# A change to a kernel

A Trainium2 kernel in Tile. Each change is traced through the code before it is run; then its result is given, and at the end why.

## The inputs

From the reference program:

~~~python
D_MODEL = 1024
BATCH = 1
SEQ = 512
DEPTH = 2
N_MIXERS = 2
N_POOL_LAYERS = (DEPTH + 1) // 2
N_MLA_LAYERS = DEPTH // 2
POOL_WINDOWS = (2, 4, 8, 16)
N_POOL_GROUPS = len(POOL_WINDOWS)
POOL_GROUP = D_MODEL // N_POOL_GROUPS
N_HEADS = D_MODEL // 128
QK_NOPE_DIM = 128
QK_ROPE_DIM = 64
V_HEAD_DIM = 128
Q_LORA_RANK = 3 * D_MODEL // 8
KV_LORA_RANK = D_MODEL // 8
QK_HEAD_DIM = QK_NOPE_DIM + QK_ROPE_DIM
ROPE_THETA = 10000.0
Q_BLOCK = 128
D_FF = ((8 * D_MODEL // 3 + 255) // 256) * 256
RMS_EPS = 1e-6
DEPTH_2 = 1
PLE_DIM = 256
D_MIX = D_MODEL
HEAD_DIM = 64
CONV_W = D_MIX // 4
CONV_K = 3
NSA_HEADS = 6
NSA_KV_HEADS = 2
NSA_GROUP = NSA_HEADS // NSA_KV_HEADS
NSA_W = NSA_HEADS * HEAD_DIM
NSA_KV_W = NSA_KV_HEADS * HEAD_DIM
CMP_BLOCK = 32
CMP_STRIDE = 16
SLC_BLOCK = 64
SLC_TOPK = 16
WIN = 512
FORCE_SCORE = 1e4
DIL_PAIRS = ((128, 1), (512, 4), (2048, 16))
DIL_HEADS_PER_PAIR = 2
DIL_HEADS = DIL_HEADS_PER_PAIR * len(DIL_PAIRS)
DIL_BLOCK = 128
def setup_inputs(seed=0):
    out = dict(first_inputs(seed))
    for name, value in second_inputs(seed + 1).items():
        if name != "x":
            out[name + "_2"] = value
    return out
def setup_inputs(seed=0):
    import zlib
    import numpy as np
    out = dict(_drawn_inputs(seed))
    spreads = {}
    factors = {'norm_mix': 3.482,
     'norm_ffn': 3.234,
     'norm_final': 8.878,
     'pool_scale': 3.473,
     'mla_q_norm': 8.0,
     'mla_kv_norm': 8.0,
     'conv_b_2': 78.855,
     'norm_mix_2': 5.715,
     'cmp_pe_2': 25.025,
     'p_2': 8.0,
     'cmp_w1_2': 3.026,
     'w_ple_gate_2': 8.0,
     'w_ple_proj_2': 8.0}
    for name, (base, spread) in spreads.items():
        noise = np.random.default_rng([zlib.crc32(name.encode()), seed]).standard_normal(out[name].shape)
        drawn = base * np.exp(spread * noise) if base else spread * noise
        out[name] = __import__('jax').numpy.asarray(drawn.astype(out[name].dtype))
    for name, factor in factors.items():
        out[name] = (out[name] * factor).astype(out[name].dtype)
    return out
~~~

## The kernel

This version passes the check below. Parts that the changes do not touch are left out, as marked.

~~~python
import itertools
import math
from contextlib import ExitStack, contextmanager
import numpy as np
import concourse.bass as bass
import concourse.tile as tile
from concourse import mybir
F32 = mybir.dt.float32
F32R = mybir.dt.float32r
I32 = mybir.dt.int32
AF = mybir.ActivationFunctionType
OP = mybir.AluOpType
AX = mybir.AxisListType.X
PSUM = bass.MemoryType.PSUM
RAW = 4
TMP = 4
T = 512
D = 1024
KT = D // 128
DFF = 2816
EPS = 1e-6
BIG = 1.0e30
POOL_WINDOWS = (2, 4, 8, 16)
R_MIX0, R_FFN0, R_MIX1, R_FFN1 = 0, 8, 16, 24
R_FIN, R_PSC, R_MIX2, R_QN, R_KVN, R_CW, R_CB, R_PE, R_END = 32, 40, 48, 56, 59, 60, 66, 68, 100
C_AB, C_AC, C_AH, C_AZ = 0, 256, 512, 768
C_NQ, C_KC, C_VC, C_KS, C_VS, C_KW, C_VW = 1024, 1408, 1536, 1664, 1792, 1920, 2048
C_NG, C_NZ, C_DQ, C_DK, C_DV, C_DZ = 2176, 2194, 2578, 2962, 3346, 3730
PT_OFF = {0: 0, 1: 512, 3: 896, 2: 1024}
def shape_constants():
# ... lines 31 to 37 left out
    same = (p[None, :] // 32 == p[:, None] // 32) & (p[None, :] <= p[:, None])
# ... lines 39 to 45 left out
    for v in range(2):
        for g, win in enumerate(POOL_WINDOWS):
            cnt = np.minimum(o + 1 + 128 * v, win).astype(np.float32)
            pool[:, v, g] = np.where((d >= 0) & (d < win), 1.0 / cnt[None, :], 0.0)
# ... lines 50 to 53 left out
    inv = np.tile(inv.astype(np.float32), 4).reshape(128, 1)
    c["tab"] = np.concatenate([ident, cm, prev, tri, dm2, cmpm.reshape(128, 128), inv], axis=1)
    return c
def gain_table(i):
    rows = [i["norm_mix"][0], i["norm_ffn"][0], i["norm_mix"][1], i["norm_ffn"][1], i["norm_final"], i["pool_scale"][0],
            i["norm_mix_2"][0], i["mla_q_norm"][0], i["mla_kv_norm"][0], i["conv_w_2"][0], i["conv_b_2"][0], i["cmp_pe_2"][0]]
    return np.ascontiguousarray(np.concatenate([np.asarray(r).reshape(-1, 128) for r in rows]).T)
def laid_out(inputs):
    a = {n: np.asarray(inputs[n]) for n in _INS}
    a["gains"] = gain_table(a)
    a["xT"] = a["x"][0].T
    a["pT"] = a["p_2"][0, 0].T
    for n, c in shape_constants().items():
        a["c_" + n] = c
    return {n: np.ascontiguousarray(v) for n, v in a.items()}
class Build:
    def __init__(self, tc, I, out, stop=None):
        self.tc, self.nc, self.I, self.out, self.stop = tc, tc.nc, I, out, stop
    def run(self):
        with ExitStack() as ctx:
# ... lines 74 to 76 left out
            first = ctx.enter_context(ExitStack())
            first.enter_context(self.banks_of("first", mm=6, t=2))
            with self.phase("p0"):
                self.pool_layer()
            if self.stop == "pool":
                return self.dump()
            with self.phase("rope"):
                self.outer = self.sb
                with self.phase("f0"):
                    self.ffn(0, R_MIX1, self.rope_tables)
                if self.stop == "ffn0":
                    return self.dump()
                self.mla(first)
            if self.stop == "mla":
                return self.dump()
            with self.phase("f1", mm=6, t=2):
                self.ffn(1, R_END)
            with self.phase("b2"):
                self.block2()
            with self.phase("tail", mm=4, s=2, t=2):
                self.tail()
    def dump(self):
        for m in range(KT):
            self.nc.sync.dma_start(self.out[m * 128:(m + 1) * 128, :], self.x[m])
    def storage(self):
        e = lambda name: self.stack_.enter_context(self.tc.tile_pool(name=name, bufs=1))
        self.cp = e("cp")
        self.xp = e("xp")
        self.ap = e("ap")
        self.wp = e("wp")
        self.sp = e("sp")
    @contextmanager
    def phase(self, name, **banks):
        with ExitStack() as c:
            old = self.sb, self.banks, self.ps
            self.sb = c.enter_context(self.tc.tile_pool(name=name, bufs=1, reuse_waits="tile"))
            if banks:
                c.enter_context(self.banks_of(name, **banks))
            yield
            self.sb, self.banks, self.ps = old
    @contextmanager
    def banks_of(self, name, **banks):
        old = self.banks, self.ps
        with self.tc.tile_pool(name=name + "ps", bufs=1, space=PSUM, reuse_waits="tile") as ps:
            self.banks, self.ps = banks, ps
            yield
            self.banks, self.ps = old
    sb = ps = banks = None
    acc = {}
    def g(self, tag, bufs=1, dt=F32, shape=(128, 512), name=None, pool=None):
        return (pool or self.sb).tile(list(shape), dt, name=name or tag, tag=tag, bufs=bufs)
    def small(self, name, n=1, bufs=2):
        return self.sp.tile([128, n], F32, name=name, tag=f"{name}{n}", bufs=bufs)
    def bank(self, tag, name):
        return self.ps.tile([128, 512], F32, name=name, tag=tag, bufs=self.banks[tag])
    def weight(self, loads, name, n=1024, eng=None):
        nc = self.nc
        raw = self.wp.tile([128, n], F32, name=name + "_raw", tag="raw", bufs=RAW)
        for view, src in loads:
            nc.sync.dma_start(view(raw), src)
        hi = self.wp.tile([128, n], F32R, name=name + "_hi", tag="whi", bufs=4)
        lo = self.wp.tile([128, n], F32R, name=name + "_lo", tag="wlo", bufs=4)
        nc.scalar.copy(hi, raw)
        (eng or nc.vector).tensor_tensor(lo, raw, hi.bitcast(F32), op=OP.subtract)
        return hi, lo
    def wcols(self, w, r0, nk, c0, nc_, name, eng=None):
        src = w[r0:r0 + nk * 128, c0:c0 + nc_].rearrange("(k p) c -> p k c", p=128)
        v = lambda t: t.rearrange("p (k c) -> p k c", k=nk)
        hi, lo = self.weight([(v, src)], name, nk * nc_, eng)
        return v(hi), v(lo)
    def mm3(self, ps, w, x, start, stop):
        mm = self.nc.tensor.matmul
        mm(ps, w[0], x[0], start=start, stop=False)
        mm(ps, w[0], x[1], start=False, stop=False)
        mm(ps, w[1], x[0], start=False, stop=stop)
    def split(self, src, pair, gain=None):
        nc = self.nc
        hi, lo = pair
        if gain is None:
            nc.scalar.copy(hi, src)
            nc.vector.tensor_tensor(lo, src, hi.bitcast(F32), op=OP.subtract)
        else:
            nc.scalar.activation(hi, src, AF.Copy, scale=gain)
            nc.vector.scalar_tensor_tensor(lo, src, gain, hi.bitcast(F32), op0=OP.mult, op1=OP.subtract)
        return hi, lo
    def pair(self, tag, bufs=1):
        return self.g(tag + "h", bufs, F32R), self.g(tag + "l", bufs, F32R)
    def act_pair(self, m):
        hi = self.ap.tile([128, 512], F32R, name=f"ahi{m}", tag="ahi", bufs=8)
        lo = self.ap.tile([128, 512], F32R, name=f"alo{m}", tag="alo", bufs=8)
        return hi, lo
    def gain(self, row, m=0):
        return self.gt[:, row + m:row + m + 1]
    def constants(self):
        nc, I = self.nc, self.I
        c = lambda shape, name, dt=F32: self.cp.tile(list(shape), dt, name=name)
# ... lines 173 to 181 left out
        self.x = [self.xp.tile([128, 512], F32, name=f"x{m}") for m in range(KT)]
        self.rbc = c([128, 512], "rbc")
    def late_constants(self):
        nc, I = self.nc, self.I
        c = lambda shape, name, dt=F32: self.cp.tile(list(shape), dt, name=name)
        tab = c([128, 1153], "tab")
        nc.sync.dma_start(tab, I["c_tab"])
        self.ident = tab[:, 0:128]
        self.cm = tab[:, 128:640]
        self.dm0 = tab[:, 640:896]
        self.dm2 = tab[:, 896:1024]
        self.cmpm = tab[:, 1024:1152].rearrange("p (b n) -> p b n", b=4)
        self.inv = tab[:, 1152:1153]
    def column_sums(self, ssq, name, t=None, ones=None):
        nc = self.nc
        t = self.bank("t", name + "_ps") if t is None else t
        for c in range(4):
            nc.tensor.matmul(t[:, c:c + 1], ssq[:, c * 128:(c + 1) * 128], self.ones if ones is None else ones, start=True, stop=True)
        return t[:, :4]
    def rstd(self, sums, n, name):
        nc = self.nc
        v = self.small(f"{name}_v", sums.shape[-1])
        nc.vector.tensor_scalar(v, sums, 1.0 / n, EPS, op0=OP.mult, op1=OP.add)
        return self.rsqrt(v, name), v
    def rsqrt(self, v, name):
        nc = self.nc
        y, e = (self.small(f"{name}_{q}", v.shape[-1]) for q in "ye")
        nc.scalar.activation(y, v, AF.Sqrt)
        nc.vector.reciprocal(y, y)
        nc.vector.tensor_tensor(e, y, v, op=OP.mult)
        nc.vector.scalar_tensor_tensor(e, e, -0.5, y, op0=OP.mult, op1=OP.mult)
        nc.vector.scalar_tensor_tensor(y, e, 1.5, y, op0=OP.add, op1=OP.mult)
        return y
    def spread_bank(self, cols, t):
        for c in range(4):
            self.nc.tensor.transpose(t[:, c * 128:(c + 1) * 128], cols[:, c:c + 1].to_broadcast([128, 128]), self.ident)
    def spread(self, cols, out):
        t = self.bank("t", "spread_ps")
        self.spread_bank(cols, t)
        self.nc.vector.tensor_copy(out, t)
        return out
    def accumulate(self, acc, sq):
        if acc is None:
            return sq
        self.nc.vector.tensor_tensor(acc, acc, sq, op=OP.add)
        return acc
    def boundary(self, m, row):
        if m == 0:
            self.acts = []
        self.acts.append(self.split(self.x[m], self.act_pair(m), self.gain(row, m)))
    def squares(self, m, tmp, row=None, eng=None):
        if m == 0:
            self.acc[row] = tmp()
        sq = tmp() if m else self.acc[row]
        if row is None:
            self.nc.scalar.activation(sq, self.x[m], AF.Square)
        else:
            self.nc.scalar.activation(sq, self.x[m], AF.Square, scale=self.gain(row, m))
        if m:
            (eng or self.nc.vector).tensor_tensor(self.acc[row], self.acc[row], sq, op=OP.add)
    def boundary_end(self, t=None):
        rcol, self.vcol = self.rstd(self.column_sums(self.acc[None], "bsum", t), D, "brstd")
        self.spread(rcol, self.rbc)
    def pool_layer(self):
        nc, I = self.nc, self.I
# ... lines 247 to 256 left out
        zr = self.wp.tile([128, 640], F32R, name="zr", tag="whi", bufs=4)
# ... lines 258 to 263 left out
        for k in range(4):
            ss = self.small("ss0")
            junk = self.wp.tile([128, 1024], F32, name="junk", tag="wlo", bufs=4)
# ... lines 267 to 292 left out
    def ffn(self, i, row, mid=None):
        nc, I = self.nc, self.I
        wg, wu, wd = I["ffn_w_gate"][i], I["ffn_w_up"][i], I["ffn_w_down"][i]
        acts, rbc = self.acts, self.rbc
        tb = self.bank("t", "bsum")
        def gate_up(c):
            res = []
            for w, nm in ((wg, "g"), (wu, "u")):
                b = [self.bank("mm", f"{nm}{i}_{c}_{j}") for j in range(2)]
                for kh in range(2):
                    blk = self.wcols(w, kh * 512, 4, c * 256, 256, f"w{nm}{i}_{c}_{kh}")
                    for k in range(4):
                        kk = kh * 4 + k
                        for j in range(2):
                            self.mm3(b[j], [a[:, k, j * 128:(j + 1) * 128] for a in blk], acts[kk], kk == 0, kk == 7)
                res.append(b)
                if c == 0 and nm == "u":
                    for m in range(KT):
                        self.squares(m, lambda: self.g("tmp", TMP))
                    self.boundary_end(tb)
            mids = []
            for j in range(2):
                t = self.g("gr", 3)
                nc.vector.tensor_tensor(t, res[0][j], rbc, op=OP.mult)
                nc.scalar.activation(t, t, AF.Silu)
                u = self.g("ur", 3)
                nc.vector.tensor_tensor(u, res[1][j], rbc, op=OP.mult)
                nc.vector.tensor_tensor(u, u, t, op=OP.mult)
                mids.append(self.split(u, self.pair("mid", 8)))
            return mids
        def down(k0, mids, last):
            n = len(mids)
            wcol = 1024 // n
            for q in range(1024 // wcol):
                blk = self.wcols(wd, k0 * 128, n, q * wcol, wcol, f"wd{i}_{k0}_{q}")
                for j in range(wcol // 128):
                    m = q * (wcol // 128) + j
                    ps = self.bank("mm", f"d{i}_{k0}_{m}")
                    for k in range(n):
                        self.mm3(ps, [a[:, k, j * 128:(j + 1) * 128] for a in blk], mids[k], k == 0, k == n - 1)
                    nc.vector.tensor_tensor(self.x[m], ps, self.x[m], op=OP.add)
                    if last:
                        self.boundary(m, row)
                        tmp = lambda: self.g("ur", 3) if m else self.g("gr", 3)
                        if i == 1: self.squares(m, tmp, None, nc.vector)
                        if i == 1:
                            self.squares(m, tmp, R_FIN, nc.gpsimd)
        pend = []
        for group in ((0,), (1, 2), (3, 4), (5, 6), (7, 8), (9, 10)):
            mids = []
            if group[0] == 5 and mid is not None:
                mid()
            for c in group:
                mids += gate_up(c)
            if pend:
                down(*pend, False)
            pend = (2 * group[0], mids)
        down(*pend, True)
    def rope_tables(self):
        nc, I = self.nc, self.I
        pi = self.g("gr", 3, I32)
        src = I["positions"]
# ... lines 355 to 380 left out
    def rotate(self, ps, cos, sin):
# ... lines 382 to 384 left out
        nc.vector.tensor_tensor(a, ps, cos, op=OP.mult)
# ... lines 386 to 392 left out
        return a
    def stack(self, src, h, tag, bufs, eng=None):
        nc = self.nc
        s = self.g(tag, bufs, F32R)
        own, oth = slice(64 * h, 64 * h + 64), slice(64 - 64 * h, 128 - 64 * h)
        nc.scalar.copy(s[own], src[own])
        (eng or nc.vector).tensor_tensor(s[oth], src[own], s[own].bitcast(F32), op=OP.subtract)
        return s
    def causal_probs(self, scores, name, coef=None, scale=None):
        nc = self.nc
        P = self.g("p", 2, shape=(128, 1280))
# ... lines 404 to 431 left out
        hi = self.g("pth", 2, F32R, (128, w_all))
        lo = self.g("ptl", 2, F32R, (128, w_all))
# ... lines 434 to 443 left out
    def causal_values(self, ps, v, pt, start, stop):
        for j in range(4):
            n = 512 - 128 * j
            self.mm3(ps[:, 128 * j:], v(j), [a[:, PT_OFF[j]:PT_OFF[j] + n] for a in pt], start and j == 0, stop and j == 3)
    def mla(self, first):
        nc, I = self.nc, self.I
        wdn, wuq, wukv, wo = I["mla_w_down"][0], I["mla_w_uq"][0], I["mla_w_ukv"][0], I["mla_w_o"][0]
        out = self.outer
        opair = lambda tag: (self.g(tag + "h", 1, F32R, pool=out), self.g(tag + "l", 1, F32R, pool=out))
        with self.phase("mlah"):
# ... lines 454 to 457 left out
            def down(c0):
                b = [self.bank("mm", f"dn{c0}_{j}") for j in range(2)]
                for kh in range(2):
                    blk = self.wcols(wdn, kh * 512, 4, c0, 256, f"wdn{c0}_{kh}")
                    for k in range(4):
                        kk = kh * 4 + k
                        for j in range(2):
                            self.mm3(b[j], [a[:, k, j * 128:(j + 1) * 128] for a in blk], acts[kk], kk == 0, kk == 7)
                return b
            def factor(sq, n, name):
                v = self.small(name + "_v", 4)
                self.column_sums(sq, name, tf[:, n:n + 4], self.third if n == 0 else self.ones)
                nc.vector.scalar_tensor_tensor(v, self.vcol, 128.0 * EPS, tf[:, n:n + 4], op0=OP.mult, op1=OP.add)
                nc.vector.tensor_scalar(v, v, 1.0 / 128.0, None, op0=OP.mult)
                return self.rsqrt(v, name)
            def sum_squares(m, ps, acc):
                cq[m] = self.split(ps, opair(f"cq{m}"), self.gain(R_QN, m))
                sq = tmp()
                nc.scalar.activation(sq, ps, AF.Square)
                return self.accumulate(acc, sq)
# ... lines 478 to 481 left out
            raw = self.wp.tile([128, 512], F32, name="wkr_raw", tag="raw", bufs=RAW)
            rv = raw.rearrange("p (k c) -> p k c", k=8)
            nc.sync.dma_start(rv, wdn[:, 512:576].rearrange("(k p) c -> p k c", p=128))
            wkr = self.wp.tile([128, 8, 128], F32R, name="wkr", tag="whi", bufs=4)
# ... lines 486 to 518 left out
            fq = self.cp.tile([128, 2, 4], F32, name="fq")
# ... lines 520 to 525 left out
            with self.banks_of("mla1", mm=3, o=1, s=2, t=2):
                next(heads, None)
    def mla_heads(self, wuq, wukv, wo, cq, ckv, kr, fq):
        nc = self.nc
        cos, sin = self.cos, self.sin
        heads, vals, rope, wkv, wqn = {}, {}, {}, {}, {}
        wq4 = wuq.rearrange("(k p) (h c) -> p k h c", p=128, c=192)
        def rope_pair(hp):
            if hp % 2 == 0:
                v = lambda t: t.rearrange("p (k h c) -> p k h c", k=3, h=4)
                loads = [((lambda t, k=k: v(t)[:, k]), wq4[:, k, 2 * hp:2 * hp + 4, 128:192]) for k in range(3)]
                self.wqr = [a.rearrange("p (k c) -> p k c", k=3) for a in self.weight(loads, f"wqr{hp}", 768, nc.gpsimd)]
            ps = self.bank("mm", f"qr{hp}")
            for k in range(3):
                self.mm3(ps, [a[:, k, (hp % 2) * 128:(hp % 2 + 1) * 128] for a in self.wqr], cq[k], k == 0, k == 2)
            qr = self.rotate(ps, cos, sin)
            for h in range(2):
                rope[2 * hp + h] = self.stack(qr, h, "qst", 4, nc.gpsimd)
        def weights(hp):
            v2 = lambda t: t.rearrange("p (k h c) -> p k h c", k=3, h=2)
            loads = [((lambda t, k=k: v2(t)[:, k]), wq4[:, k, 2 * hp:2 * hp + 2, 0:128]) for k in range(3)]
            wqn[hp] = [v2(a) for a in self.weight(loads, f"wqn{hp}", 768, nc.gpsimd)]
            wkv[hp] = self.weight([(lambda t: t, wukv[:, hp * 512:(hp + 1) * 512])], f"wkv{hp}", 512, nc.gpsimd)
        def value_pair(hp):
            wv = [a.rearrange("p (h c) -> p h c", h=2)[:, :, 128:256] for a in wkv[hp]]
            for c2 in range(2):
                ps = self.bank("mm", f"v{hp}{c2}")
                for c in range(2):
                    s = slice((2 * c2 + c) * 128, (2 * c2 + c + 1) * 128)
                    self.mm3(ps[:, c * 256:(c + 1) * 256].rearrange("p (h e) -> p h e", h=2), [a[:, s] for a in ckv], wv, True, True)
                vals[hp, c2] = self.split(ps, self.act_pair(f"v{hp}{c2}"))
        def query_key(h):
            hp, h2 = h // 2, h % 2
            ps = self.bank("mm", f"qn{h}")
            for k in range(3):
                self.mm3(ps, [a[:, k, h2] for a in wqn[hp]], cq[k], k == 0, k == 2)
            q = self.split(ps, self.pair("qn", 3))
            ps = self.bank("mm", f"kn{h}")
            self.mm3(ps, [a[:, h2 * 256:h2 * 256 + 128] for a in wkv[hp]], ckv, True, True)
            heads[h] = (rope.pop(h), q, self.split(ps, self.pair("kn", 3)))
        def attend(h):
            st, q, k_ = heads.pop(h)
            half = slice(64 * (h % 2), 64 * (h % 2) + 64)
            def scores(s, i, n):
                b = slice(i * 128, (i + 1) * 128)
                mm = nc.tensor.matmul
                mm(s, q[0][:, b], k_[0][:, :n], start=True, stop=False)
                mm(s, q[0][:, b], k_[1][:, :n], start=False, stop=False)
                mm(s, q[1][:, b], k_[0][:, :n], start=False, stop=False)
                mm(s, st[:, b], kr[0][:, :n], start=False, stop=False)
                mm(s, st[half, b], kr[1][half, :n], start=False, stop=True)
# ... lines 577 to 579 left out
            return self.split(ps, self.act_pair(f"o{h}"))
        def out_proj(k0, o, last):
            for q in range(4):
                blk = self.wcols(wo, k0 * 128, 4, q * 256, 256, f"wo{k0}_{q}")
                for j in range(2):
                    m = 2 * q + j
                    ps = self.bank("mm", f"wo{k0}_{m}")
                    for k in range(4):
                        self.mm3(ps, [a[:, k, j * 128:(j + 1) * 128] for a in blk], o[k], k == 0, k == 3)
                    nc.vector.tensor_tensor(self.x[m], ps, self.x[m], op=OP.add)
                    if last:
                        self.boundary(m, R_FFN1)
# ... lines 592 to 610 left out
    def boundary2_end(self):
        nc = self.nc
        t = self.bank("t", "fsum")
        self.column_sums(self.acc[None], "fsum", t=t[:, 0:4])
        self.column_sums(self.acc[R_FIN], "fsum2", t=t[:, 4:8])
        v = self.small("vv", 8)
        nc.vector.tensor_scalar(v, t[:, :8], 1.0 / D, None, op0=OP.mult)
        nc.vector.tensor_scalar(v[:, :4], v[:, :4], EPS, None, op0=OP.add)
        nc.vector.scalar_tensor_tensor(v[:, 4:], v[:, :4], EPS, v[:, 4:], op0=OP.mult, op1=OP.add)
        y = self.rsqrt(v, "frstd")
        self.spread(y[:, 4:], self.rbc)
        self.r1, self.r2 = y[:, :4], y[:, 4:]
    def norm_x(self):
        r1b = self.spread(self.r1, self.g("tmp", TMP))
        for k in range(KT):
            self.nc.vector.scalar_tensor_tensor(self.x[k], self.x[k], self.gain(R_FIN, k), r1b, op0=OP.mult, op1=OP.mult)
    def proj(self, segs, name):
        w = self.I["w_in_2"][0]
        b, blks = [], []
        ncol = 128 * len(segs)
        for kh in range(2):
            loads = []
            nk = 4
            view = lambda t: t.rearrange("p (k c) -> p k c", k=nk)
            rows = w[kh * 512:(kh + 1) * 512]
            if len(segs) == 2 and not isinstance(segs[0], tuple) and segs[1] == segs[0] + 128:
                loads.append((view, rows[:, segs[0]:segs[0] + 256].rearrange("(k p) c -> p k c", p=128)))
            else:
                for j, s in enumerate(segs):
                    parts = s if isinstance(s, tuple) else (s,)
                    wd = 128 // len(parts)
                    for q, c0 in enumerate(parts):
                        o = j * 128 + q * wd
                        loads.append(((lambda t, o=o, wd=wd: view(t)[:, :, o:o + wd]), rows[:, c0:c0 + wd].rearrange("(k p) c -> p k c", p=128)))
            blks.append([view(a) for a in self.weight(loads, f"{name}w{kh}", nk * ncol)])
        for j in range(len(segs)):
            b.append(self.bank("mm", f"{name}_{j}"))
            for k in range(8):
                self.mm3(b[j], [a[:, k % 4, j * 128:(j + 1) * 128] for a in blks[k // 4]], self.acts[k], k == 0, k == 7)
        return b
    def scaled(self, ps, tag="tmp", bufs=TMP, by=None, pool=None):
        t = self.g(tag, bufs, pool=pool)
        self.nc.vector.tensor_tensor(t, ps, self.rbc if by is None else by, op=OP.mult)
        return t
    def silu2(self, ps, tag):
        t = self.scaled(ps, tag, 1, pool=self.outer)
        th = self.g("tmp", TMP)
        self.nc.scalar.activation(th, t, AF.Tanh, scale=0.5)
        self.nc.vector.scalar_tensor_tensor(t, th, 1.0, t, op0=OP.add, op1=OP.mult)
        return t
    def keys(self, kf, tag, bufs=1):
        nc = self.nc
        kd = []
        lo = self.g(tag + "l", bufs, F32R)
        for h in range(2):
            s = slice(64 * h, 64 * h + 64)
            o = slice(64 - 64 * h, 128 - 64 * h)
            t = self.g(f"{tag}{h}", bufs, F32R)
            nc.scalar.copy(t[s], kf[s])
            nc.scalar.copy(t[o], kf[s])
            nc.vector.tensor_tensor(lo[s], kf[s], t[s].bitcast(F32), op=OP.subtract)
            kd.append(t)
        return kd, lo
    def values(self, vf, tag, bufs=1):
        nc = self.nc
        t = self.bank("t", tag + "_t")
        for b in range(4):
            nc.tensor.transpose(t[:, b * 128:(b + 1) * 128], vf[:, b * 128:(b + 1) * 128], self.ident)
        tv = t.rearrange("p (b h e) -> p b h e", b=4, h=2)
        hi = self.g(tag + "h", bufs, F32R, (128, 4, 192))
        lo = self.g(tag + "l", bufs, F32R, (128, 4, 192))
        for a in (hi, lo):
            nc.vector.tensor_copy(a[:, :, 64:128], self.zeros[:, :].unsqueeze(1).to_broadcast([128, 4, 64]))
        for h in range(2):
            s = slice(128 * h, 128 * h + 64)
            nc.scalar.copy(hi[:, :, s], tv[:, :, h])
            nc.vector.tensor_tensor(lo[:, :, s], tv[:, :, h], hi[:, :, s].bitcast(F32), op=OP.subtract)
        return hi, lo
    def branch_gates(self):
# ... lines 690 to 692 left out
        raw = self.wp.tile([128, 144], F32, name="wng_raw", tag="raw", bufs=RAW)
        nc.sync.dma_start(v(raw), w[:, C_NG:C_NG + 18].rearrange("(k p) c -> p k c", p=128))
        wg = self.wp.tile([128, 8, 36], F32R, name="wng", tag="whi", bufs=4)
        nc.scalar.copy(wg[:, :, :18], v(raw))
        nc.vector.tensor_tensor(wg[:, :, 18:], v(raw), wg[:, :, :18].bitcast(F32), op=OP.subtract)
        ps = self.bank("mm", "ng")
# ... lines 699 to 711 left out
        gates = self.cp.tile([128, 4, 18], F32, name="gates")
        nc.vector.tensor_tensor(gates, tv[:, :, 0], self.r2.unsqueeze(2).to_broadcast([128, 4, 18]), op=OP.mult)
        g2 = self.cp.tile([128, 4, 18], F32, name="gates2")
# ... lines 715 to 719 left out
    def compressed(self, qfs):
        nc, I = self.nc, self.I
# ... lines 722 to 745 left out
        h1s = self.cp.tile([128, 62], F32, name="h1s")
        th = self.cp.tile([128, 62], F32, name="h1t")
# ... lines 748 to 752 left out
        w2 = self.cp.tile([128, 64], F32, name="w2")
        nc.sync.dma_start(w2, I["cmp_w2_2"][0].rearrange("v h e -> (v h) e"))
        kcf = self.cp.tile([128, 32], F32, name="kcf")
# ... lines 756 to 760 left out
        vcf = self.cp.tile([128, 128], F32, name="vcf")
# ... lines 762 to 792 left out
        nc.vector.reciprocal(den, den)
        dv = den.rearrange("p (b r g) -> p b r g", b=4, r=3)
        for r in range(3):
            nc.vector.tensor_tensor(dv[:, :, r], dv[:, :, r], gv[:, :, r, :, 0], op=OP.mult)
        nc.vector.tensor_tensor(pch, pch, den.unsqueeze(2).to_broadcast([128, 24, 32]), op=OP.mult)
        pcx, pcy = self.g("qf", 3), self.g("qf", 3)
        t = self.bank("t", "pcx_t")
        for b4 in range(4):
# ... lines 801 to 807 left out
    def short_conv(self):
        nc = self.nc
        b = self.proj([C_AC, C_AC + 128], "ac")
        us = [self.scaled(b[j]) for j in range(2)]
        b = self.proj([C_AH, C_AH + 128], "ah")
        ys = []
        for j in range(2):
            u = us[j]
            ah = self.scaled(b[j])
            nc.vector.tensor_tensor(u, ah, u, op=OP.mult)
            y = self.g(f"ya{j}", pool=self.outer)
            nc.vector.tensor_scalar(y, u, self.gain(R_CW, 4 + j), self.gain(R_CB, j), op0=OP.mult, op1=OP.add)
            nc.vector.scalar_tensor_tensor(y[:, 1:], u[:, :511], self.gain(R_CW, 2 + j), y[:, 1:], op0=OP.mult, op1=OP.add)
            nc.vector.scalar_tensor_tensor(y[:, 2:], u[:, :510], self.gain(R_CW, j), y[:, 2:], op0=OP.mult, op1=OP.add)
            ys.append(y)
        b = self.proj([C_AB, C_AB + 128], "ab")
        for j in range(2):
            t = self.scaled(b[j])
            nc.vector.scalar_tensor_tensor(ys[j], ys[j], 0.5, t, op0=OP.mult, op1=OP.mult)
        b = self.proj([C_AZ, C_AZ + 128], "az")
        for j in range(2):
            z = self.scaled(b[j])
            th = self.g("tmp", TMP)
            nc.scalar.activation(th, z, AF.Tanh, scale=0.5)
            nc.vector.scalar_tensor_tensor(z, th, 1.0, z, op0=OP.add, op1=OP.mult)
            nc.vector.tensor_tensor(ys[j], ys[j], z, op=OP.mult)
        return ys
    def perm(self, a, gi):
        if gi == 0:
            return a
        if gi == 1:
            return a.rearrange("p (l r) -> p r l", r=4)
        return a.rearrange("p (l g r) -> p g r l", g=4, r=4)
    def plain(self, a, gi):
        if gi == 0:
            return a
        if gi == 1:
            return a.rearrange("p (r l) -> p r l", r=4)
        return a.rearrange("p (g r l) -> p g r l", g=4, r=4)
    def dilated_inputs(self, gi):
        nc = self.nc
        def permuted(ps, by):
            t = self.g("tmp", TMP)
            nc.vector.tensor_tensor(self.plain(t, gi), self.perm(ps, gi), self.perm(by, gi), op=OP.mult)
            return t
        b = self.proj([C_DQ + 128 * gi, C_DK + 128 * gi], f"dqk{gi}")
        qf = permuted(b[0], self.rq)
        qs = [self.stack(qf, h, "dqs", 4) for h in range(2)]
        keys = self.keys(permuted(b[1], self.rbc), "dk", 2)
        b = self.proj([C_DV + 128 * gi], f"dv{gi}")
        return qs, keys, self.values(permuted(b[0], self.rbc), "dv", 2)
    def dilated(self, gi, inputs, num):
        nc = self.nc
        qs, (kd, klo), vv = inputs
        mt = self.cp.tile([128, 4, 2], F32, name=f"dm{gi}")
        dt = self.cp.tile([128, 4, 2], F32, name=f"dd{gi}")
        o = self.bank("o", f"do{gi}")
        for h in range(2):
            hs = slice(64 * h, 64 * h + 64)
            P = self.g("p", 2, shape=(128, 896))
            def score(out_, i, k0, n):
                bq = slice(i * 128, (i + 1) * 128)
                nc.tensor.matmul(out_, qs[h][:, bq], kd[h][:, k0:k0 + n], start=True, stop=False)
                nc.tensor.matmul(out_, qs[h][hs, bq], klo[hs, k0:k0 + n], start=False, stop=True)
            if gi == 0:
                offs, w = [0, 128, 384, 640], [128, 256, 256, 256]
                for i in range(4):
                    n = w[i]
                    s = self.bank("s", f"ds{gi}{h}{i}")
                    score(s[:, :n], i, max(i - 1, 0) * 128, n)
                    mask = self.dm0
                    nc.vector.tensor_tensor_reduce(P[:, offs[i]:offs[i] + n], s[:, :n], mask[:, 256 - n:], op0=OP.add, op1=OP.min,
                                                   scale=1.0, scalar=3.0e38, accum_out=mt[:, i, h:h + 1])
            else:
                offs, w = [0, 128, 256, 384], [128] * 4
                s = self.bank("s", f"ds{gi}{h}")
                mask = self.cm[:, 384:] if gi == 1 else self.dm2
                for i in range(4):
                    c = slice(i * 128, (i + 1) * 128)
                    score(s[:, c], i, i * 128, 128)
                for i in range(4):
                    c = slice(i * 128, (i + 1) * 128)
                    nc.vector.tensor_tensor_reduce(P[:, c], s[:, c], mask, op0=OP.add, op1=OP.min,
                                                   scale=1.0, scalar=3.0e38, accum_out=mt[:, i, h:h + 1])
            for i in range(4):
                pv = P[:, offs[i]:offs[i] + w[i]]
                nc.scalar.activation(pv, pv, AF.Exp, bias=mt[:, i, h:h + 1], scale=-1.0, accum_out=dt[:, i, h:h + 1])
            if gi == 0:
                pt = self.transpose_split([[(0, 0, 0), (0, 1, 0), (1, 1, 1), (1, 2, 0)], [(2, 2, 1), (2, 3, 0), (3, 3, 1)]], P, offs, f"d{gi}{h}", 896)
            else:
                pt = self.transpose_split([[(i, i, 0) for i in range(4)]], P, offs, f"d{gi}{h}", 896)
            for j in range(4):
                vj = [a[:, j, 64 * h:64 * h + 128] for a in vv]
                step, n = (256, 256 if j < 3 else 128) if gi == 0 else (128, 128)
                ov, pj = o[:, j * 128:j * 128 + n], [a[:, j * step:j * step + n] for a in pt]
                first, last = h == 0 and j == 0, h == 1 and j == 3
                cuts = ((0, 128), (128, 256)) if n == 256 and h == 0 and j else ((0, n),)
                for c0, c1 in cuts:
                    nc.tensor.matmul(ov[:, c0:c1], vj[0], pj[0][:, c0:c1], start=first, stop=False)
                nc.tensor.matmul(ov, vj[0], pj[1], start=False, stop=False)
                nc.tensor.matmul(ov, vj[1], pj[0], start=False, stop=last)
        nc.scalar.copy(self.perm(num, gi), self.plain(o, gi))
        return num, mt, dt
    def dilated_merge(self, st, zd):
        nc = self.nc
        def broadcast(cols, gi, tag, bufs=1):
            e = self.g("bcast", 2, shape=(128, 4, 2, 64))
            nc.vector.tensor_copy(e, cols.unsqueeze(3).to_broadcast([128, 4, 2, 64]))
            t = self.bank("t", "bcast_t")
            for b4 in range(4):
                nc.tensor.transpose(t[:, b4 * 128:(b4 + 1) * 128], e[:, b4].rearrange("p h e -> p (h e)"), self.ident)
            o = self.g(tag, bufs)
            nc.scalar.copy(self.perm(o, gi), self.plain(t, gi))
            return o
        mb = [broadcast(st[gi][1], gi, f"mb{gi}") for gi in range(3)]
        M = self.g("M")
        nc.vector.tensor_tensor(M, mb[0], mb[1], op=OP.min)
        nc.vector.tensor_tensor(M, M, mb[2], op=OP.min)
        acc = None
        for gi in range(3):
            nc.vector.tensor_tensor(mb[gi], mb[gi], M, op=OP.subtract)
            nc.scalar.activation(mb[gi], mb[gi], AF.Exp, scale=-1.0)
            db = broadcast(st[gi][2], gi, "db", 3)
            nc.vector.tensor_tensor(db, db, mb[gi], op=OP.mult)
            acc = self.accumulate(acc, db)
        nc.vector.reciprocal(acc, acc)
        for gi in range(3):
            nc.vector.tensor_tensor(mb[gi], mb[gi], acc, op=OP.mult)
            nc.vector.tensor_tensor(zd[gi], st[gi][0], zd[gi], op=OP.mult)
            nc.vector.scalar_tensor_tensor(zd[gi], zd[gi], 0.5, mb[gi], op0=OP.mult, op1=OP.mult)
        return zd
    def block2(self):
        nc, I = self.nc, self.I
        self.outer = self.sb
        st = []
        with self.phase("nsa", mm=3, o=1, s=2, t=2):
            self.boundary2_end()
            self.rq = self.g("rq", pool=self.outer)
            nc.vector.tensor_scalar(self.rq, self.rbc, -(64.0 ** -0.5), None, op0=OP.mult)
            yb, zd, ya = self.sparse_attention()
            self.norm_x()
        with self.phase("dil", mm=3, o=1, s=2, t=2):
            num = [self.g(f"num{gi}") for gi in range(3)]
            with self.phase("dil1"):
                tasks = [self.dilated_inputs(gi) for gi in range(2)]
                st.append(self.dilated(0, tasks[0], num[0]))
                tasks.append(self.dilated_inputs(2))
                st.append(self.dilated(1, tasks[1], num[1]))
                st.append(self.dilated(2, tasks[2], num[2]))
            with self.phase("dil2"):
                yc = self.dilated_merge(st, zd)
        with self.phase("wout", mm=6, t=2):
            self.mix_out(ya, yb, yc)
    def sparse_attention(self):
        nc = self.nc
        nz_seg = [(C_NZ + 64 * r, C_NZ + 64 * (3 + r)) for r in range(3)]
        nq_seg = [(C_NQ + 64 * r, C_NQ + 64 * (3 + r)) for r in range(3)]
        qst, qfs = {}, []
        for r0, segs in ((0, nq_seg[:2]), (2, [nq_seg[2], C_KS])):
            b = self.proj(segs, f"nq{r0}")
            for j in range(2):
                if segs[j] is C_KS:
                    ks = self.keys(self.scaled(b[j]), "ks")
                else:
                    qf = self.scaled(b[j], "qf", 3, self.rq)
                    qfs.append(qf)
                    for gq in range(2):
                        qst[r0 + j, gq] = self.stack(qf, gq, f"nqs{r0 + j}{gq}", 1)
        cmp_ = self.compressed(qfs)
        next(cmp_)
        gates = self.branch_gates()
        b = self.proj([C_VS, C_KW], "vskw")
        vs = self.values(self.scaled(b[0]), "vs")
        kw = self.keys(self.scaled(b[1]), "kw")
        next(cmp_)
        b = self.proj([C_VW], "vw")
        vw = self.values(self.scaled(b[0]), "vw")
        pcx, pcy, vcf = cmp_.send(gates)
        def heads(r):
            o = self.bank("o", f"no{r}")
            cs = slice(64 * (r % 2), 64 * (r % 2) + 64)
            src = pcx if r < 2 else pcy
            nc.tensor.matmul(o, vcf[cs], src[cs], start=True, stop=False)
            for gq in range(2):
                hs = slice(64 * gq, 64 * gq + 64)
                for br, ((kd, klo), vv) in enumerate(((ks, vs), (kw, vw))):
                    def scores(s, i, n):
                        bq = slice(i * 128, (i + 1) * 128)
                        nc.tensor.matmul(s, qst[r, gq][:, bq], kd[gq][:, :n], start=True, stop=False)
                        nc.tensor.matmul(s, qst[r, gq][hs, bq], klo[hs, :n], start=False, stop=True)
                    pt = self.causal_probs(scores, f"n{r}{gq}{br}", lambda i: gates[:, i, (gq * 3 + r) * 3 + 1 + br:(gq * 3 + r) * 3 + 2 + br])
                    self.causal_values(o, lambda j: [a[:, j, 64 * gq:64 * gq + 128] for a in vv], pt, False, gq == 1 and br == 1)
            return o
        def gated(o, z):
            nc.vector.scalar_tensor_tensor(z, o, 0.5, z, op0=OP.mult, op1=OP.mult)
        b = self.proj(nz_seg[:2], "nz01")
        zn = [self.silu2(b[j], f"zn{j}") for j in range(2)]
        gated(heads(0), zn[0])
        b = self.proj([nz_seg[2], C_DZ], "nz2dz0")
        zn.append(self.silu2(b[0], "zn2"))
        zd = [self.silu2(b[1], "zd0")]
        gated(heads(1), zn[1])
        b = self.proj([C_DZ + 128, C_DZ + 256], "dz12")
        zd += [self.silu2(b[j], f"zd{j + 1}") for j in range(2)]
        gated(heads(2), zn[2])
        ya = self.short_conv()
        return zn, zd, ya
    def mix_out(self, ya, yb, yc):
        nc = self.nc
        wo = self.I["w_out_2"][0]
        rows = [[0], [128], [256, 448], [320, 512], [384, 576], [640], [768], [896]]
        ys = [self.split(y, self.act_pair(n)) for n, y in enumerate(ya + yb + yc)]
        for grp in range(2):
            for q in range(4):
                v = lambda t: t.rearrange("p (k c) -> p k c", k=4)
                loads = []
                for k in range(4):
                    rr = rows[grp * 4 + k]
                    n = 128 // len(rr)
                    for a_, r0 in enumerate(rr):
                        loads.append(((lambda t, k=k, a_=a_, n=n: v(t)[a_ * n:(a_ + 1) * n, k]), wo[r0:r0 + n, q * 256:(q + 1) * 256]))
                blk = [v(a) for a in self.weight(loads, f"wout{grp}_{q}")]
                for j in range(2):
                    m = 2 * q + j
                    ps = self.bank("mm", f"wout{grp}_{m}")
                    for k in range(4):
                        self.mm3(ps, [a[:, k, j * 128:(j + 1) * 128] for a in blk], ys[grp * 4 + k], k == 0, k == 3)
                    nc.vector.tensor_tensor(self.x[m], ps, self.x[m], op=OP.add)
    def tail(self):
        nc, I = self.nc, self.I
        hs = [self.split(self.x[m], self.act_pair(m)) for m in range(KT)]
        pt = []
        for k in range(2):
            pr = self.g(f"pr{k}")
            nc.sync.dma_start(pr, I["pT"][k * 128:(k + 1) * 128])
            pt.append(self.split(pr, self.pair(f"pT{k}")))
        gf = []
        for h in range(2):
            t = self.g(f"gfin{h}")
            src = I["norm_final_2"]
            nc.sync.dma_start(t, bass.AP(tensor=src.tensor, offset=src.offset + h * 512, ap=[[0, 128], [1, 512]]))
            gf.append(t)
        ss = self.cp.tile([128, 4, 2], F32, name="fss")
        outs = {}
        def token_chunk(c, h, gb, wp, last):
            tok = slice(c * 128, (c + 1) * 128)
            pb = self.bank("s", f"pb{h}{c}")
            for k in range(2):
                self.mm3(pb, [a[:, tok] for a in pt[k]], [a[:, k] for a in wp], k == 0, k == 1)
            tb = self.bank("t", f"tb{h}{c}")
            for k in range(4):
                nc.tensor.transpose(tb[:, k * 128:(k + 1) * 128], self.x[4 * h + k][:, tok], self.ident)
            gb = gb() if callable(gb) else gb
            sg = self.g("sg", 3)
            nc.scalar.activation(sg, gb, AF.Tanh, scale=0.5)
            if last:
                warm = self.small("warm")
# ... lines 1065 to 1073 left out
        def finish(chunks):
            c0, n = chunks[0], len(chunks)
            ms = self.small("fms", n)
            nc.vector.tensor_tensor(ms, ss[:, c0:c0 + n, 0], ss[:, c0:c0 + n, 1], op=OP.add)
            r, _ = self.rstd(ms, D, "fr")
            for c in chunks:
                for h in range(2):
                    o = outs[c, h]
                    if h == 0:
                        nc.scalar.activation(o, o, AF.Copy, scale=r[:, c - c0:c - c0 + 1])
                    else:
                        nc.vector.tensor_scalar(o, o, r[:, c - c0:c - c0 + 1], None, op0=OP.mult)
                    nc.sync.dma_start(self.out[0, c * 128:(c + 1) * 128, h * 512:(h + 1) * 512], o)
        def half(h):
            wp = self.wcols(I["w_ple_proj_2"][0], 0, 2, h * 512, 512, f"wpp{h}")
            blk = [self.wcols(I["w_ple_gate_2"][0], k2 * 256, 2, h * 512, 512, f"wpg{h}_{k2}") for k2 in range(4)]
            return wp, lambda k: [a[:, k % 2] for a in blk[k // 2]]
        wp, wg = half(0)
        gb = [self.bank("mm", f"gb0{c}") for c in range(4)]
        for k in range(KT):
            for c in range(4):
                self.mm3(gb[c], [a[:, c * 128:(c + 1) * 128] for a in hs[k]], wg(k), k == 0, k == 7)
        for c in range(4):
            token_chunk(c, 0, gb[c], wp, False)
        wp, wg = half(1)
        for c in range(4):
            def gates():
                b = self.bank("mm", f"gb1{c}")
                for k in range(KT):
                    self.mm3(b, [a[:, c * 128:(c + 1) * 128] for a in hs[k]], wg(k), k == 0, k == 7)
                return b
            token_chunk(c, 1, gates, wp, c == 3)
            if c == 2:
                finish([0, 1, 2])
        finish([3])
_INS = ["x", "positions", "norm_mix", "norm_ffn", "norm_final", "pool_w", "pool_scale", "mla_w_down", "mla_q_norm",
        "mla_w_uq", "mla_kv_norm", "mla_w_ukv", "mla_w_o", "ffn_w_gate", "ffn_w_up", "ffn_w_down", "p_2",
        "norm_mix_2", "w_in_2", "conv_w_2", "conv_b_2", "cmp_pe_2", "cmp_w1_2", "cmp_w2_2", "w_out_2", "w_ple_gate_2",
        "w_ple_proj_2", "norm_final_2"]
def kernel(**inputs):
    import concourse.bacc as bacc
# ... lines 1115 to 1117 left out
    for name, a in laid_out(inputs).items():
        key = f"in_{name}_dram"
        arrays[key] = a
        views[name] = nc.dram_tensor(key, a.shape, mybir.dt.from_np(a.dtype), kind="ExternalInput").ap()
    out = nc.dram_tensor("out_0_dram", (1, T, D), F32, kind="ExternalOutput").ap()
    with tile.TileContext(nc, schedule_with_timeline_sim=True) as tc:
        Build(tc, views, out).run()
    r = run_bass_kernel_spmd(nc, [arrays], core_ids=[0])
    return r.results[0]["out_0_dram"]
~~~

## The check

Each version is built for the chip and then run in the instruction-level simulator with its race detector on. The run must end, and the outputs must be finite and agree with the reference within bounds. A version can fail by a data race, a semaphore race, a deadlock, NaN or inf, wrong values, a read of memory that it has not written, or a refusal by the build. The simulator fills memory that was never written with NaN and refuses most reads of bytes that still belong to an earlier tile. Tile gives a tile its slot at its first write; tiles of one tag take their slots in the order in which the code first writes them, while other ready work may be reordered; a deadlock over slots is found when the kernel is built.

## Change 1, to the kernel above

~~~diff
--- before.py
+++ after.py
@@ -91,10 +91,11 @@
                 return self.dump()
             with self.phase("f1", mm=6, t=2):
                 self.ffn(1, R_END)
-            with self.phase("b2"):
-                self.block2()
-            with self.phase("tail", mm=4, s=2, t=2):
-                self.tail()
+            with self.banks_of("b2", mm=3, o=1, s=2, t=2):
+                with self.phase("b2"):
+                    self.block2()
+                with self.phase("tail"):
+                    self.tail()
     def dump(self):
         for m in range(KT):
             self.nc.sync.dma_start(self.out[m * 128:(m + 1) * 128, :], self.x[m])
@@ -847,15 +848,15 @@
     def dilated_inputs(self, gi):
         nc = self.nc
         def permuted(ps, by):
-            t = self.g("tmp", TMP)
+            t = self.g("tmp", 3)
             nc.vector.tensor_tensor(self.plain(t, gi), self.perm(ps, gi), self.perm(by, gi), op=OP.mult)
             return t
         b = self.proj([C_DQ + 128 * gi, C_DK + 128 * gi], f"dqk{gi}")
         qf = permuted(b[0], self.rq)
-        qs = [self.stack(qf, h, "dqs", 4) for h in range(2)]
-        keys = self.keys(permuted(b[1], self.rbc), "dk", 2)
+        qs = [self.stack(qf, h, "dqs", 6) for h in range(2)]
+        keys = self.keys(permuted(b[1], self.rbc), "dk", 3)
         b = self.proj([C_DV + 128 * gi], f"dv{gi}")
-        return qs, keys, self.values(permuted(b[0], self.rbc), "dv", 2)
+        return qs, keys, self.values(permuted(b[0], self.rbc), "dv", 3)
     def dilated(self, gi, inputs, num):
         nc = self.nc
         qs, (kd, klo), vv = inputs
@@ -940,24 +941,21 @@
         nc, I = self.nc, self.I
         self.outer = self.sb
         st = []
-        with self.phase("nsa", mm=3, o=1, s=2, t=2):
+        with self.phase("nsa"):
             self.boundary2_end()
             self.rq = self.g("rq", pool=self.outer)
             nc.vector.tensor_scalar(self.rq, self.rbc, -(64.0 ** -0.5), None, op0=OP.mult)
             yb, zd, ya = self.sparse_attention()
             self.norm_x()
-        with self.phase("dil", mm=3, o=1, s=2, t=2):
+        with self.phase("dil"):
             num = [self.g(f"num{gi}") for gi in range(3)]
             with self.phase("dil1"):
-                tasks = [self.dilated_inputs(gi) for gi in range(2)]
-                st.append(self.dilated(0, tasks[0], num[0]))
-                tasks.append(self.dilated_inputs(2))
-                st.append(self.dilated(1, tasks[1], num[1]))
-                st.append(self.dilated(2, tasks[2], num[2]))
+                tasks = [self.dilated_inputs(gi) for gi in range(3)]
+                for gi in range(3):
+                    st.append(self.dilated(gi, tasks[gi], num[gi]))
             with self.phase("dil2"):
                 yc = self.dilated_merge(st, zd)
-        with self.phase("wout", mm=6, t=2):
-            self.mix_out(ya, yb, yc)
+        self.mix_out(ya + yb + yc)
     def sparse_attention(self):
         nc = self.nc
         nz_seg = [(C_NZ + 64 * r, C_NZ + 64 * (3 + r)) for r in range(3)]
@@ -1012,26 +1010,26 @@
         gated(heads(2), zn[2])
         ya = self.short_conv()
         return zn, zd, ya
-    def mix_out(self, ya, yb, yc):
+    def mix_out(self, y):
         nc = self.nc
         wo = self.I["w_out_2"][0]
         rows = [[0], [128], [256, 448], [320, 512], [384, 576], [640], [768], [896]]
-        ys = [self.split(y, self.act_pair(n)) for n, y in enumerate(ya + yb + yc)]
-        for grp in range(2):
-            for q in range(4):
-                v = lambda t: t.rearrange("p (k c) -> p k c", k=4)
+        ys = [self.split(a, self.act_pair(n)) for n, a in enumerate(y)]
+        for k0, nk, wc in ((0, 5, 128), (5, 3, 256)):
+            for q in range(1024 // wc):
+                v = lambda t: t.rearrange("p (k c) -> p k c", k=nk)
                 loads = []
-                for k in range(4):
-                    rr = rows[grp * 4 + k]
+                for k in range(nk):
+                    rr = rows[k0 + k]
                     n = 128 // len(rr)
                     for a_, r0 in enumerate(rr):
-                        loads.append(((lambda t, k=k, a_=a_, n=n: v(t)[a_ * n:(a_ + 1) * n, k]), wo[r0:r0 + n, q * 256:(q + 1) * 256]))
-                blk = [v(a) for a in self.weight(loads, f"wout{grp}_{q}")]
-                for j in range(2):
-                    m = 2 * q + j
-                    ps = self.bank("mm", f"wout{grp}_{m}")
-                    for k in range(4):
-                        self.mm3(ps, [a[:, k, j * 128:(j + 1) * 128] for a in blk], ys[grp * 4 + k], k == 0, k == 3)
+                        loads.append(((lambda t, k=k, a_=a_, n=n: v(t)[a_ * n:(a_ + 1) * n, k]), wo[r0:r0 + n, q * wc:(q + 1) * wc]))
+                blk = [v(a) for a in self.weight(loads, f"wout{k0}_{q}", nk * wc)]
+                for j in range(wc // 128):
+                    m = q * (wc // 128) + j
+                    ps = self.bank("mm", f"wout{k0}_{m}")
+                    for k in range(nk):
+                        self.mm3(ps, [a[:, k, j * 128:(j + 1) * 128] for a in blk], ys[k0 + k], k == 0, k == nk - 1)
                     nc.vector.tensor_tensor(self.x[m], ps, self.x[m], op=OP.add)
     def tail(self):
         nc, I = self.nc, self.I
@@ -1089,7 +1087,7 @@
             blk = [self.wcols(I["w_ple_gate_2"][0], k2 * 256, 2, h * 512, 512, f"wpg{h}_{k2}") for k2 in range(4)]
             return wp, lambda k: [a[:, k % 2] for a in blk[k // 2]]
         wp, wg = half(0)
-        gb = [self.bank("mm", f"gb0{c}") for c in range(4)]
+        gb = [self.bank("mm" if c < 3 else "o", f"gb0{c}") for c in range(4)]
         for k in range(KT):
             for c in range(4):
                 self.mm3(gb[c], [a[:, c * 128:(c + 1) * 128] for a in hs[k]], wg(k), k == 0, k == 7)
~~~

### Trace

1. The hunks in the diff's order.
 - `run`: one PSUM pool `b2` with mm=3, o=1, s=2, t=2 now spans `block2` and `tail`. `tail` previously had its own mm=4, s=2, t=2.
 - `dilated_inputs`: tag `tmp` goes 4 to 3, `dqs` 4 to 6, `dk0`/`dk1`/`dkl` 2 to 3, `dvh`/`dvl` 2 to 3.
 - `block2`: the per-phase banks go. All three `dilated_inputs` run before the three `dilated` calls. The `wout` phase goes.
 - `mix_out`: takes one list, and groups K as 5 blocks of 128 columns, then 3 blocks of 256 columns, instead of 4 and 4.
 - `tail`: `gb[3]` moves to tag `o`.

2. Bank bookkeeping. 3+1+2+2 = 8 banks of 2 KiB, and the Trainium skill's PSUM page gives 8 banks per partition. Is another PSUM pool still open? The pool of `phase("f1", mm=6, t=2)` closes before the new `with`. `banks_of` sets `self.banks, self.ps`; `phase("b2")` without banks saves those and sets only `self.sb`, so `nsa`, `dil`, `dil1`, `dil2` and `tail` all see the same dictionary. Tags asked for in printed code are t, mm, o and s, all keys of it.

3. Where does `mix_out` allocate with its phase gone? It uses `act_pair` (pool `ap`), `weight` (pool `wp`) and `bank("mm", ...)`. None goes through `self.sb`, which is now pool `b2`. The old `mm=6` becomes 3: each `ps` is written by `nk*3` matmuls and then released by `tensor_tensor(self.x[m], ps, self.x[m])`. Only one is needed at a time, so three slots cannot close a cycle.

4. The new task order, slot by slot. Each `dilated_inputs` makes two `dqs` tiles, one each of `dk0`, `dk1`, `dkl`, and one each of `dvh`, `dvl`. Three calls make 6, 3 and 3. All three calls now precede the first `dilated`, which reads task 0, so all must live together if the code order is kept, and the counts 6, 3, 3 match exactly. No tile has to wait for a reader that comes later in the code.

 `tmp`: call 0 makes qf, kf, vf in three slots. Call 1's qf needs one slot back. qf of call 0 is last read by `stack`, kf by `keys`, vf by the transposes in `values`; all of these lie within call 0. The bank `t` used by `values` is read by `scalar.copy` and `tensor_tensor` and then freed. So call 1 and call 2 advance. No other printed `tmp` request falls in pool `dil1`, so the count is not mixed there.

5. PSUM in those calls. `proj` takes two `mm` banks (dq, dk), each released by its `permuted` multiply. Then one bank for dv. Trips: call 0 uses 3 tiles, and call 1's dq takes the first freed slot. In `dilated`, `o` has one slot: gi=1's `o` is first written after `scalar.copy(self.perm(num, gi), self.plain(o, gi))` of gi=0, which follows its matmuls. The three `o` tiles thus take turns. `transpose_split` is left out; its requests come after the inputs, from tags of the same counts.

6. Space, since `dil1` grows. Bytes per partition:
 - `dil1`: `tmp` 3·2048 = 6144; `dqs` 6·2048 = 12288; `dk` 9·2048 = 18432; `dv` 6·3072 = 18432; `p` 2·3584 = 7168. If `transpose_split` holds the printed `pth`/`ptl` at w_all=896, that adds 4·3584 = 14336. Sum 76800. `num` adds 6144, giving 82944. Formerly `dil1` plus `num` was 68608.
 - Outer pool `b2`: rq, zn 3, zd 3, ya 2 = 9·2048 = 18432.
 - `xp` 16384, `ap` 16·2048 = 32768, `wp` 12·4096 = 49152.
 
 These sum to 199680. Printed `cp` tiles: tab 4612, rbc 2048, gates 576, h1s/th 496, w2 256, kcf 128, vcf 512, the six `dm`/`dd` 192, fq 32, fss 32; about 8.9 KB, and `sp` adds roughly 2.6 KB. That is near 211200 against about 212992 (208 KiB), so this needs a second yardstick, because lines 173 to 181 are left out.

7. The yardstick is `nsa`, which sits on the same outer pools and which the change does not enlarge. Printed `nsa`: `tmp` 8192, `qf` 6144, six `nqs` 12288, ks 6144, kw 6144, vs 6144, vw 6144, `p` 2·5120 = 10240, `pth`/`ptl` at 1280 columns 20480. Sum 81920. `dil1` with `num` exceeds that by 1024 bytes. `compressed` also works on `pch`, viewed as [128, 24, 32] = 3072 bytes; its allocation line is left out. If it lies in the phase pool under a tag of its own, `nsa` is 84992 and stays the larger phase. If it lies in `cp`, the forecast total is about 214300, too much. The printed sum fits; some risk remains.

8. `mix_out` shapes. For (0, 5, 128): q runs 0..7, the tile is 5·128 = 640 columns, and m = q·1 + 0 covers 0..7. For (5, 3, 256): q runs 0..3, 768 columns, m = 2q+j covers 0..7. Both are below 1024, the size of `raw`, `whi` and `wlo`.

 Does the lambda `v` see a later `nk`? `weight` calls each view at once, and `blk` is formed in the same iteration, so `nk` is the current one. The inner lambdas bind k, a_, n by default argument.

 Rows: first group uses `rows[0..4]`, second `rows[5..7]`. For k=2, `[256, 448]`, n=64: view `[0:64, 2]` gets 256..319, `[64:128, 2]` gets 448..511; both destinations are [64, 128], like the sources `wo[r0:r0+64, q*128:(q+1)*128]`. The halves fill all 128 partitions of each block, so the `scalar.copy` over 640 columns reads only loaded bytes.

9. Order of operands: `ya + yb + yc` is 2+3+3 = 8 tiles, and yb is zn while yc is zd, the same list as before. Matmul flags: start at k==0, stop at k==nk-1, a full bank per group, so `first_mm` clears only its own bank. The sum over 5 and 3 blocks adds into `self.x[m]` twice, as 4 and 4 did. The value is the same apart from rounding order.

10. `tail`. `gb` now takes three `mm` banks plus `o`, four different banks, open together over k. Who held `o` last? `dilated(2)`, released by its `scalar.copy`. The `mm` slots come free as the adds of `mix_out` finish, and `hs` needs those adds first, so there is no reverse edge. In half 1 `gates` asks for one `mm` bank per c; gb00 is freed once `token_chunk(0, 0, ...)` has used it, and that chunk precedes in the code. Part of `token_chunk` is left out; its printed requests are s and t, with unchanged counts.

 `half` makes five weight tiles for four `whi` slots: in half 0 the first gate block frees a slot after k=1. In half 1 the release hangs on how `pb` is drained, in lines left out. The diff changes neither that ring nor the s and t counts that limit it.

11. Lifetimes across the pool closing. zn, zd, ya live in pool `b2`, still open when `mix_out` runs inside `block2`. `zd` is finished by `dilated_merge`, and its writers are tracked by tile, so removing the `wout` phase removes no needed wait. `num` is read in `dil2`, inside `dil`.

12. Weighing. Slot counts, banks, indices and views all close. The riskiest new access is the three-deep set of `dqs`/`dk`/`dv` tiles held together; counts 6, 3 and 3 close it for slots, and step 6's sum closes it for space only narrowly. The forecast is a pass, with refusal for lack of SBUF space the leading alternative.

Verdict before the run: it passes the check (chance of passing: 84 in 100).

### Result

The version deadlocked.

~~~text
DeadlockException: Deadlock detected!
Tile wpg1_3_hi_10502 (needed by I-10504, InstTensorCopy from kernel.py::140) is waiting for a slot of tag 'whi' of pool 'wp' (bufs=4); all of that tag's slots are held by wpg1_0_hi_10484, wpg1_1_hi_10490, wpg1_2_hi_10496, wpp1_hi_10478.
Tile pb12_10596 (needed by I-10597, InstMatmult from kernel.py::150) is waiting for a slot of tag 's' of pool 'b2ps' (bufs=2); all of that tag's slots are held by pb10_10506, pb11_10551.
Tile tb12_10603 (needed by I-10604, InstMatmult from kernel.py::1057) is waiting for a slot of tag 't' of pool 'b2ps' (bufs=2); all of that tag's slots are held by tb10_10513, tb11_10558.
Tile gb13_10676 (needed by I-10677, InstMatmult from kernel.py::150) is waiting for a slot of tag 'mm' of pool 'b2ps' (bufs=3); all of that tag's slots are held by gb10_10518, gb11_10563, gb12_10608.
If the tiles on a line above must be live at the same time, raise bufs= for their tag or give some of them another tag.
  line 1121, in kernel: with tile.TileContext(nc, schedule_with_timeline_sim=True) as tc:
~~~

## Trying a fix

Half 1 of `tail` makes five weight pairs for four `whi` slots: `wpp1` and `wpg1_0` to `wpg1_2` hold them, and `wpg1_3` waits. `wpp1` serves `pb13`, which comes after `pb12`, itself waiting on `s`. `wpg1_0` is read at k=0 and 1 of all four gate products, so its release needs `gb13` to start. That tile waits for `mm`: `gb10` to `gb12` hold the three slots and need `wpg1_3` for k=6 and 7, which closes the circle. With `mm=4` all four could be open together. The change cut `mm` to 3 and moved only half 0's `gb[3]` to `o`. A repair must supply a fourth bank in half 1. Tag `o` is idle after `gb03`, whereas a fourth `mm` slot would make nine banks.

~~~diff
--- before.py
+++ after.py
@@ -1097,5 +1097,5 @@
         for c in range(4):
             def gates():
-                b = self.bank("mm", f"gb1{c}")
+                b = self.bank("mm" if c < 3 else "o", f"gb1{c}")
                 for k in range(KT):
                     self.mm3(b, [a[:, c * 128:(c + 1) * 128] for a in hs[k]], wg(k), k == 0, k == 7)
~~~

`gb13` takes the `o` slot once `token_chunk(3, 0, ...)` has finished with `gb03`, so all four products can run k=0 and 1, free `wpg1_0` and admit `wpg1_3`. `gb10` then completes and its chunk drains `s` and `t`. The total stays at eight banks and SBUF is unchanged. `gates` is called in its own iteration, so its `c` is right. The remaining risk is a later fault that this deadlock hid; it looks small. Chance of passing: 92 in 100.

The patched version passed the check.

The pass confirms that a fourth bank in half 1 breaks the cycle for the check; the patched version was not run on a chip. The patch cures the fault and keeps the shared pool of eight banks. The forecast's "drains `s` and `t`" rests partly on lines 1065 to 1073, which are left out. Half 1 still has five weight pairs for four slots, so it still depends on four open banks. The try's "A repair must supply a fourth bank in half 1" is too strict: putting the `wpp1` pair under another tag, as the message offers, would leave four slots for the four gate blocks and also break the cycle, if SBUF has the room.

## Why change 1 failed

The rule, from the message and the check, is that tiles which must live together need that many slots, and a ring with more tiles than slots advances only if every reader of some held tile can run. Before the change, four `mm` banks let all four gate products of half 1 be open together, so the first gate block could be released while none of them was complete.

On a chip. The build stops while the instructions are being ordered, so no program exists and nothing reaches a chip.

The trace in hindsight. Step 10 went wrong. It saw the place, "`half` makes five weight tiles for four `whi` slots", and noted that `gates` asks for one `mm` bank per c. It then let the release hang "on how `pb` is drained" and closed on "The diff changes neither that ring nor the s and t counts that limit it". The diff changed a third count, `mm`, from 4 to 3, which step 1 had recorded.

For half 1 the step named only the draining of `pb`, and did not ask when a gate block comes free there. The loops differ: half 0 runs `k` outside `c`, while half 1 runs all `k` inside each `c`. Listing the readers of `wpg1_0` against three `mm` slots would have shown the cycle, and that moving `gb[3]` to `o` in half 0 alone left half 1 one bank short.

Step 12's "banks ... all close" fell with it. The patched version keeps the enlarged `dil1`, so the space risk of steps 6 and 7 was not the fault.

To carry over. When a change lowers the slot count of a tag, recheck each ring with more tiles than slots whose readers need slots of that tag: list every reader of the tile whose release is awaited, and count how many slots of the lowered tag, here accumulation banks, must be held before its last reader can run.
